# A change to a kernel

A Trainium2 kernel in Tile. Each change is traced through the code before it is run; then its result is given, and at the end why.

## The inputs

From the reference program:

~~~python
D_MODEL = 1024
BATCH = 1
SEQ = 512
DEPTH = 2
DEC_BATCH = 8
DEC_SEQ = 1
PAST_LEN = 1024
PAGE_SIZE = 128
N_A = DEPTH // 2
N_B = DEPTH - N_A
MEM_TOKENS = 256
MEM_HEADS = 4
MEM_W = D_MODEL // 4
MEM_HD = MEM_W // MEM_HEADS
MIX_MAIN = D_MODEL - MEM_W
RET_HEADS = 6
RET_HD = MIX_MAIN // RET_HEADS
RET_CHUNK = 128
SWA_HEADS = 12
SWA_KV_HEADS = 4
SWA_HD = MIX_MAIN // SWA_HEADS
WINDOW = 128
D_FF = 4 * D_MODEL
EPS = 1e-6
kernel_name = 'yoco_retention_swa_sink_memory_decoder'
F32 = jnp.float32
_drawn_inputs = setup_inputs
def setup_inputs(seed: int = 0) -> dict:
    key = jax.random.key(seed)
    ks = jax.random.split(key, 24)
    nrm = lambda k, shape, s: s * jax.random.normal(k, shape, jnp.float32)
    gain = lambda k, shape: 1.0 + 0.02 * jax.random.normal(k, shape, jnp.float32)
    return {
        'x_prompt': nrm(ks[0], (BATCH, SEQ, D_MODEL), 1.0),
        'x_sample': nrm(ks[1], (DEC_BATCH, DEC_SEQ, D_MODEL), 1.0),
        'cache_mem_k': nrm(ks[2], (DEPTH, DEC_BATCH, MEM_TOKENS, MEM_HEADS, MEM_HD), 1.0),
        'cache_mem_v': nrm(ks[3], (DEPTH, DEC_BATCH, MEM_TOKENS, MEM_HEADS, MEM_HD), 1.0),
        'state_ret': nrm(ks[4], (N_A, DEC_BATCH, RET_HEADS, RET_HD, RET_HD), 0.3),
        'cache_swa_k': nrm(ks[5], (DEC_BATCH, WINDOW, SWA_KV_HEADS, SWA_HD), 1.0),
        'cache_swa_v': nrm(ks[6], (DEC_BATCH, WINDOW, SWA_KV_HEADS, SWA_HD), 1.0),
        'mem_prompt': nrm(ks[7], (BATCH, MEM_TOKENS, D_MODEL), 1.0),
        'norm_mix': gain(ks[8], (DEPTH, D_MODEL)),
        'w_in_a': nrm(ks[9], (N_A, D_MODEL, 4 * MIX_MAIN + MEM_W), D_MODEL ** -0.5),
        'w_out_a': nrm(ks[10], (N_A, MIX_MAIN + MEM_W, D_MODEL), (MIX_MAIN + MEM_W) ** -0.5),
        'w_in_b': nrm(ks[11], (N_B, D_MODEL, MIX_MAIN + MEM_W), D_MODEL ** -0.5),
        'w_out_b': nrm(ks[12], (N_B, MIX_MAIN + MEM_W, D_MODEL), (MIX_MAIN + MEM_W) ** -0.5),
        'attn_sinks': nrm(ks[13], (N_B, SWA_HEADS), 1.0),
        'norm_mem': gain(ks[14], (DEPTH, D_MODEL)),
        'w_mem_kv': nrm(ks[15], (DEPTH, D_MODEL, 2 * MEM_W), D_MODEL ** -0.5),
        'norm_kv': gain(ks[16], (D_MODEL,)),
        'w_kv': nrm(ks[17], (D_MODEL, 2 * SWA_KV_HEADS * SWA_HD), D_MODEL ** -0.5),
        'norm_mlp': gain(ks[18], (DEPTH, D_MODEL)),
        'w_up': nrm(ks[19], (DEPTH, D_MODEL, D_FF), D_MODEL ** -0.5),
        'w_down': nrm(ks[20], (DEPTH, D_FF, D_MODEL), D_FF ** -0.5),
        'norm_final': gain(ks[21], (D_MODEL,)),
    }
def setup_inputs(seed=0):
    import zlib
    import numpy as np
    out = dict(_drawn_inputs(seed))
    spreads = {}
    factors = {'attn_sinks': 2.854, 'norm_mem': 2.773, 'norm_kv': 7.772, 'norm_final': 7.513}
    for name, (base, spread) in spreads.items():
        noise = np.random.default_rng([zlib.crc32(name.encode()), seed]).standard_normal(out[name].shape)
        drawn = base * np.exp(spread * noise) if base else spread * noise
        out[name] = jnp.asarray(drawn.astype(out[name].dtype))
    for name, factor in factors.items():
        out[name] = (out[name] * factor).astype(out[name].dtype)
    return out
~~~

## The kernel

This version passes the check below. Parts that the changes do not touch are left out, as marked.

~~~python
import itertools
import math
from contextlib import ExitStack, contextmanager
import numpy as np
import concourse.bacc as bacc
import concourse.bass as bass
import concourse.tile as tile
from concourse import mybir
from concourse.bass_utils import run_bass_kernel_spmd
F32 = mybir.dt.float32
F32R = mybir.dt.float32r
I32 = mybir.dt.int32
AF = mybir.ActivationFunctionType
ALU = mybir.AluOpType
AX = mybir.AxisListType
P = 128
D = 1024
KT = D // P
T = 512
NB = 8
TT = T + NB
HALVES = (slice(0, T // 2), slice(T // 2, TT))
EVEN = TT // 2
MEM = 256
RH = 6
NCH = T // P
SH = 12
FFG = 8
FK = 4
EPS = 1e-6
NEG = -1e30
DK = P ** -0.5
SCALE = 64 ** -0.5
RS = -8192.0
ROLE_7 = ('mm', 'mm', 'ws')
BUFS_F = dict(blk=2, u=5, t=5, ws=2)
WINO = ("wwwwwwww", "wwwwwwwo")
ZIP = 2
ORDER_F = "uudddd"
ROLE_D = ('wt', 'ws', 'ot')
ENG_HT = "vvvvvvvv"
ENG_HL = "pvpvpppppvvppp"
ENG_UL = "vvvvvvvv"
ENG_DW = "pppvvpvv"
ENG_DL = "vppvvppv"
ENG_T = "vvvp"
ENG_L = "vvpppvp"
ENG_R = dict(a='ppppvppv', m='pppppppv', f='pppppppv', b='vvvvvpvv', y='vppppppv')
ENG_B = "pvvvvvvv"
ENG_W = "pvppppvp"
BUFS_W = dict(wr=3, wh=3, wl=3)
BUFS_A = dict(blk=2, qkv=6, wp=2, wpT=2, qw=1, kvs=1, ld=5)
BANKS = dict(mm=3, ws=2, wt=2, ot=1)
ORDER_A = "mhhhmhhhshkkhshkhshshkkkakhaakghhaghhhggghg"
ROLE_W = "ws"
BUFS_B = dict(blk=2, wp=4, wpT=6, ld=5)
TAIL_P = (3, 5, 7)
STORES = ((1, 3, 5, 7), (0, 2, 4, 7))
KEEP = 4
POOL_W = (1, 4, 5)
POOL_N = (0, 1)
ORDER_B = "kasakkskasqqsaqwqwqwqWWooSSSoSowWoWoo"
def alibi_slopes(n):
    def pow2(m):
        start = 2.0 ** (-8.0 / m)
        return [start ** (i + 1) for i in range(m)]
    if math.log2(n).is_integer():
        s = pow2(n)
    else:
        c = 2 ** int(math.floor(math.log2(n)))
        s = pow2(c) + pow2(2 * c)[0::2][: n - c]
    return np.asarray(s, np.float32)
SLOPES = alibi_slopes(SH)
LOG_G = np.log1p(-(2.0 ** (-5.0 - np.arange(RH)))).astype(np.float32)
G1 = [float(x) for x in np.exp(LOG_G)]
GC = [float(x) for x in np.exp(np.float32(P) * LOG_G)]
def head_of(blk, half):
    return 6 * (blk // 3) + 3 * half + blk % 3
GAINS = ("mix0", "mix1", "mem0", "mem1", "kv", "mlp0", "mlp1", "final")
def constants():
# ... lines 81 to 99 left out
CONSTS = constants()
def build(tc, d, o):
    nc = tc.nc
    with ExitStack() as ctx:
        pool = lambda name, bufs, **kw: ctx.enter_context(tc.tile_pool(name=name, bufs=bufs, **kw))
        cp = pool("cp", 1)
        wp = pool("wp", 1)
# ... lines 107 to 111 left out
        now = {}
        @contextmanager
        def phase(name, **tags):
            with tc.tile_pool(name=name, bufs=1) as w:
                now["w"], now["tags"] = w, tags
                yield
        def ps(name, role):
            return pp.tile([P, 512], F32, name=name, tag=role, bufs=banks[role])
        def half(name, dt=F32, shape=None):
            return hp.tile(shape or [P, 4, TT], dt, name=name, tag="half")
        def blk(name, shape=None, tag="blk", dt=F32):
            return now["w"].tile(shape or [P, TT], dt, name=name, tag=tag, bufs=now["tags"][tag])
        def ld(name, shape):
            return blk(name, shape, "ld")
        def engine(choice, i, turn=0):
            return nc.gpsimd if choice[len(choice) // 2 * (turn % 2) + i] == "p" else nc.vector
        def small(name, shape, tag=None):
            return sp.tile(shape, F32, name=name, tag=tag or name)
        f = lambda ap: ap.bitcast(F32)
        v2 = lambda ap: ap.rearrange("p (a b) -> p a b", a=2)
        class Pair:
            def __init__(self, name):
                self.name, self.t = name, {}
            def _at(self, part, kt):
                k = part, kt // 4
                if k not in self.t:
                    self.t[k] = half(f"{self.name}{part}{kt // 4}", F32R)
                return self.t[k][:, kt % 4, :]
            def hi(self, kt, sl=slice(0, TT), rows=slice(0, P)):
                return self._at("h", kt)[rows, sl]
            def lo(self, kt, sl=slice(0, TT), rows=slice(0, P)):
                return self._at("l", kt)[rows, sl]
            def put(self, kt, src, sl=slice(0, TT), rows=slice(0, P), eng=nc.vector):
                nc.scalar.copy(out=self.hi(kt, sl, rows), in_=src)
                eng.tensor_sub(out=self.lo(kt, sl, rows), in0=src, in1=f(self.hi(kt, sl, rows)))
        gains = cp.tile([P, len(GAINS), KT], F32, name="gains")
        sinks = cp.tile([P, SH + 1], F32, name="sinks")
        xs = cp.tile([P, KT, TT], F32, name="xs")
        x = [xs[:, kt, :] for kt in range(KT)]
        nc.sync.dma_start(out=gains, in_=d["gains"])
        def const(group, get):
            n = sum(a.shape[1] for a in CONSTS[group].values())
            t = get([P, n], F32, name=group)
            nc.sync.dma_start(out=t, in_=d[group])
            out, i = [], 0
            for a in CONSTS[group].values():
                out.append(t[:, i:i + a.shape[1]])
                i += a.shape[1]
            return out
        ident, ones = const("c", cp.tile)
        def gain(name, kt):
            return gains[:, GAINS.index(name), kt:kt + 1]
        def chunk(src, n, name, place=None, eng=nc.vector, by=None):
            raw = wp.tile([P, n], F32, name=f"{name}r", tag="wr", bufs=BUFS_W["wr"])
            wh, wl = place or (wp.tile([P, n], F32R, name=f"{name}{i}", tag=f"w{i}", bufs=BUFS_W[f"w{i}"]) for i in "hl")
            def fill(s=slice(0, n)):
                nc.sync.dma_start(out=raw[:, s], in_=src[:, s])
                if by:
                    w = raw.rearrange("p (k c) -> p k c", k=KT)
                    nc.gpsimd.tensor_tensor(out=w, in0=w, in1=gains[:, GAINS.index(by), :].unsqueeze(2).to_broadcast([P, KT, n // KT]),
                                            op=ALU.mult)
                nc.scalar.copy(out=wh[:, s], in_=raw[:, s])
                eng.tensor_sub(out=wl[:, s], in0=raw[:, s], in1=f(wh[:, s]))
            return (wh, wl), fill
        def weights(*args, **kw):
            w, fill = chunk(*args, **kw)
            fill()
            return w
        def part(name, s, role="mm"):
            return ps(f"{name}{s}", role)[:, :HALVES[s].stop - HALVES[s].start]
        def product(t, w, act, b, s, order, nb, k):
            wh, wl = w
            for kt in order:
                ws = slice((b * len(k) + kt) * P, (b * len(k) + kt + 1) * P)
                for m, (w, a) in enumerate(((wh, act.hi), (wh, act.lo), (wl, act.hi))):
                    nc.tensor.matmul(t, w[:, ws], a(kt, HALVES[s]), start=kt == k[0] and m == 0, stop=kt == k[-1] and m == 2)
        def project(src, act, name, order=range(KT), nb=1, by=None):
            w = weights(src, len(order) * nb * P, name, by=by)
            for b in range(nb):
                for s, ts in enumerate(HALVES):
                    t = part(f"{name}{b}", s)
                    product(t, w, act, b, s, order, nb, order)
                    yield b, ts, t
        def split(a, kt, g):
            nc.scalar.mul(out=a.hi(kt), in_=x[kt], mul=gain(g, kt))
            nc.vector.scalar_tensor_tensor(
                out=a.lo(kt), in0=x[kt], scalar=gain(g, kt), in1=f(a.hi(kt)), op0=ALU.mult, op1=ALU.subtract)
        def cut(op, j, src, eng):
            h, l = op[:, 0, j, :], op[:, 1, j, :]
            nc.scalar.copy(out=h, in_=src)
            eng.tensor_sub(out=l, in0=src, in1=f(h))
        def operands(name, g, scale):
            op, first = {}, {}
            left, right = slice(0, EVEN), slice(EVEN, TT)
            def combine(i, j, x0, x1, alu):
                t = blk(f"{name}t{i}{j}", [P, EVEN], "t")
                engine(ENG_T, (5, 7, 6, 4).index(i)).tensor_tensor(out=t, in0=x0, in1=x1, op=alu)
                put(i, j, t)
                return t
            def put(i, j, src):
                if i not in op:
                    op[i] = half(f"{name}{i}", F32R, [P, 2, FK, EVEN])
                cut(op[i], j, src, engine(ENG_L, i - 1))
            for kt in range(KT):
                j = kt % FK
                y = blk(f"{name}xg{kt}", tag="u")
                nc.vector.scalar_tensor_tensor(out=y, in0=x[kt], scalar=gain(g, kt), in1=scale, op0=ALU.mult, op1=ALU.mult)
                if kt < FK:
                    first[j] = y
                    put(1, j, y[:, left])
                    combine(5, j, y[:, right], y[:, left], ALU.subtract)
                else:
                    b11, b12, b21, b22 = first[j][:, left], first[j][:, right], y[:, left], y[:, right]
                    t = combine(7, j, b22, b12, ALU.subtract)
                    t = combine(6, j, t, b11, ALU.add)
                    put(3, j, b22)
                    combine(4, j, b21, t, ALU.subtract)
                    put(2, j, b21)
            return op
        def times(t, w, op, more=False):
            nj = op.shape[2]
            for j in range(nj):
                c = slice(j * P, j * P + P)
                for m, (i, a) in enumerate(((0, 0), (0, 1), (1, 0))):
                    nc.tensor.matmul(t, w[i][:, c], op[:, a, j, :], start=not more and j == 0 and m == 0,
                                     stop=j == nj - 1 and m == 2, skip_group_check=more)
        def seven(src, op, u, name, turn):
            n = FK * P
            raw = [wp.tile([P, KT * P], F32, name=f"{name}r{i}", tag="wr", bufs=BUFS_W["wr"]) for i in range(2)]
            for i in range(2):
                nc.sync.dma_start(out=raw[i], in_=src[i])
            a11, a12, a21, a22 = (raw[i][:, j * n:j * n + n] for i in range(2) for j in range(2))
            ws = {}
            def parts(ids, t):
                h, l = (wp.tile([P, KT * P], F32R, name=f"{name}{i}{ids[0]}", tag=f"w{i}", bufs=BUFS_W[f"w{i}"]) for i in "hl")
                c = slice(0, len(ids) * n)
                nc.scalar.copy(out=h[:, c], in_=t)
                engine(ENG_UL, (1, 5, 3, 4).index(ids[0]), turn).tensor_sub(out=l[:, c], in0=t, in1=f(h[:, c]))
                for i, k in enumerate(ids):
                    ws[k] = h[:, i * n:i * n + n], l[:, i * n:i * n + n]
            def total(i, x0, x1, alu):
                engine(ENG_W, i, turn).tensor_tensor(out=s[i], in0=x0, in1=x1, op=alu)
            add, sub = ALU.add, ALU.subtract
            v, copy = nc.vector, nc.scalar.copy
            c11, c12, c21, c22 = (u[i][:, j * EVEN:j * EVEN + EVEN] for i in range(2) for j in range(2))
            ta, tb, tc_ = (ps(f"{name}{i}", r)[:, :EVEN] for i, r in zip("abc", ROLE_7))
            st = [blk(f"{name}s{i}", [P, 2 * n], "ws") for i in range(2)]
            s = [st[i][:, j * n:j * n + n] for i in range(2) for j in range(2)]
            parts((1, 2), raw[0])
            total(0, a21, a22, add)
            total(1, s[0], a11, sub)
            parts((5, 6), st[0])
            times(ta, ws[1], op[1])
            copy(out=c11, in_=ta)
            times(tb, ws[5], op[5])
            copy(out=c22, in_=tb)
            total(2, a12, s[1], sub)
            total(3, a11, a21, sub)
            parts((3, 7), st[1])
            times(ta, ws[6], op[6], True)
            copy(out=c12, in_=ta)
            times(tb, ws[3], op[3], True)
            v.tensor_add(out=c12, in0=tb, in1=c12)
            times(ta, ws[7], op[7], True)
            v.tensor_add(out=c22, in0=ta, in1=c22)
            parts((4,), a22)
            times(tc_, ws[2], op[2])
            v.tensor_add(out=c11, in0=tc_, in1=c11)
            times(ta, ws[4], op[4], True)
            copy(out=c21, in_=ta)
        def rsqrt(out, v):
            n = list(v.shape)
# ... lines 284 to 296 left out
        class Rms:
            def __init__(self, n, cw, name, tag, direct=False):
                self.n, self.cw, self.name, self.tag, self.direct = n, cw, name, tag, direct
                self.sums = [blk(f"{name}acc", [P, n], tag)]
            def add(self, kt, src):
                acc = self.sums[0]
                sq = acc if kt == 0 else blk(f"{self.name}sq{kt}", [P, self.n], self.tag)
                nc.scalar.square(out=sq, in_=src)
                if kt == KT - 1 and self.direct:
                    self.sums.append(sq)
                elif kt:
                    engine(ENG_R[self.name[0]], 0 if self.direct else kt).tensor_add(out=acc, in0=acc, in1=sq)
            def finish(self, before=None):
                n, cw, name = self.n, self.cw, self.name
                nch = n // cw
                t = ps(f"{name}ms", "ot")
                for i in range(nch):
                    for j, sq in enumerate(self.sums):
                        nc.tensor.matmul(t[:cw, i:i + 1], sq[:, i * cw:i * cw + cw], ones[:, 0:1],
                                         start=j == 0, stop=j == len(self.sums) - 1)
                v, y = small(f"rv{nch}", [cw, nch]), small(f"ry{nch}", [cw, nch])
                nc.vector.tensor_scalar(out=v, in0=t[:cw, 0:nch], scalar1=1.0 / D, scalar2=EPS, op0=ALU.mult, op1=ALU.add)
                if before is not None:
                    z = small(f"rz{nch}", [cw, nch])
                    nc.vector.tensor_mul(out=z, in0=before, in1=before)
                    nc.vector.scalar_tensor_tensor(out=v, in0=z, scalar=RS ** -2, in1=v, op0=ALU.mult, op1=ALU.mult)
                rsqrt(y, v)
                r = rp.tile([P, n], F32, name=f"{name}r", tag="rms")
                per = 512 // cw
                for i in range(0, nch, per):
                    k = min(per, nch - i)
                    t = ps(f"{name}mt{i}", "wt")
                    for m in range(k):
                        nc.tensor.transpose(t[:, m * cw:m * cw + cw], y[:, i + m:i + m + 1].to_broadcast([cw, P]),
                                            ident[:cw, :cw])
                    nc.scalar.mul(out=r[:, i * cw:(i + k) * cw], in_=t[:, :k * cw], mul=1.0 / RS)
                return y, r
        def rms(name, tag="blk"):
            m = Rms(TT, TT // 5, name, tag)
            for kt in range(KT):
                m.add(kt, x[kt])
            return m
        def evac(out, ts, t, r, scale=1.0):
            nc.vector.scalar_tensor_tensor(out=out[:, ts], in0=t, scalar=scale, in1=r[:, ts], op0=ALU.mult, op1=ALU.mult)
        def normed(m, jobs):
            y, r = m.finish()
            for out, scale in jobs:
                nc.vector.scalar_tensor_tensor(out=out, in0=out, scalar=scale, in1=r, op0=ALU.mult, op1=ALU.mult)
            now["norm"] = y, r
            return r
        def first(m, jobs, scale=1.0, by=None):
            for src, act, name, out in jobs:
                for _, ts, t in project(src, act, name, by=by):
                    nc.scalar.copy(out=out[:, ts], in_=t)
            return normed(m, [(j[-1], scale) for j in jobs])
        def residual(mb, ts, t):
            nc.vector.tensor_add(out=x[mb][:, ts], in0=t, in1=x[mb][:, ts])
        memkv, memx, ca, cb = {}, {}, {}, {}
        def mem_load():
            t = half("memx", shape=[P, KT, MEM])
            nc.sync.dma_start(out=t, in_=d["memT"])
            memx["x"] = [t[:, kt, :] for kt in range(KT)]
        def mem_rms():
            m = Rms(MEM, P, "mem", "qkv")
            for kt in range(KT):
                m.add(kt, memx["x"][kt])
            rt, r = m.finish()
            memx["rt"] = now["w"].tile([P, 2], F32, name="mem_rt")
            memx["r"] = now["w"].tile([P, MEM], F32, name="mem_r")
            nc.vector.tensor_scalar(out=memx["rt"], in0=rt, scalar1=1.0 / RS, scalar2=None, op0=ALU.mult)
            nc.vector.tensor_copy(out=memx["r"], in_=r)
        def mem_kv(l):
# ... lines 369 to 378 left out
            kT = keep.tile([P, 2, MEM], F32, name=f"memk{l}")
            v = keep.tile([P, 2, MEM], F32, name=f"memv{l}")
# ... lines 381 to 411 left out
                        s = ps(f"ms{l}{bl}{hh}{qp}", "ws").rearrange("p (b m) -> p b m", b=2)
# ... lines 413 to 424 left out
                    pv = ps(f"mo{l}{bl}{hh}", "ot")
                    for mh in range(2):
                        t = ps(f"mt{l}{bl}{hh}{mh}", "wt")
# ... lines 428 to 435 left out
        def mem_sample(l, qm, out):
            qdm = now["w"].tile([P, 2, NB, 32], F32, name="qdm")
# ... lines 438 to 443 left out
                s = ps(f"ss{l}{g}", "ws")[:, 0:MEM]
# ... lines 445 to 457 left out
                t = ps(f"st{l}{g}", "wt")[:, 0:MEM]
# ... lines 459 to 462 left out
                ov = ps(f"sv{l}{g}", "ot")[:, 0:MEM]
# ... lines 464 to 471 left out
                tv = ps(f"sx{l}{g}", "wt")[:, 0:MEM].rearrange("p (l j c) -> p l j c", l=2, j=4)
# ... lines 473 to 482 left out
        def retention(h, q, k, v, out):
# ... lines 484 to 486 left out
                t = ps(f"rt{h}{i}", "wt")
# ... lines 488 to 497 left out
            t = ps(f"rs{h}", "ws")
# ... lines 499 to 504 left out
            t = ps(f"rk{h}", "ws")
            for n in range(NCH):
                nc.tensor.matmul(t[:, n * P:n * P + P], ktok[:, n, :], vtok[:, n, :], start=True, stop=True)
            S = blk(f"S{h}", [P, NCH, P], "wpT")
# ... lines 509 to 517 left out
                t = ps(f"rb{h}{g}", "wt").rearrange("p (b e) -> p b e", e=P)
# ... lines 519 to 528 left out
            NG = NCH + 2
            to, ts = ps(f"ro{h}", "ot"), ps(f"rp{h}", "ws")
# ... lines 531 to 552 left out
            tx, ty = ps(f"rx{h}", "wt"), ps(f"ry{h}", "wt")
# ... lines 554 to 564 left out
                ot = ps(f"wo{kb}{qb}", "ot")
# ... lines 566 to 568 left out
                    s = [ps(f"ws{g}{qb}{i}", role if i else "ws").rearrange("p (b m) -> p b m", b=2) for i in range(2)]
# ... lines 570 to 595 left out
                        t = ps(f"wt{g}{qb}{kk}", "wt")
# ... lines 597 to 605 left out
        def win_sample(q, kT, vs, out):
# ... lines 607 to 616 left out
            for g in range(2):
                s = ps(f"wss{g}", "ws")[:, 0:P + 1]
# ... lines 619 to 632 left out
                sk = sinks[:, SH:SH + 1]
                nc.vector.tensor_reduce(out=m, in_=p, axis=AX.X, op=ALU.max)
                nc.vector.tensor_max(out=m, in0=m, in1=sk)
                nc.vector.tensor_scalar(out=nm, in0=m, scalar1=-1.0, scalar2=None, op0=ALU.mult)
# ... lines 637 to 640 left out
                nc.vector.tensor_scalar(out=p, in0=p, scalar1=sm, scalar2=None, op0=ALU.mult)
                yield
                t = ps(f"wst{g}", "wt")
                nc.tensor.transpose(t[:, 0:P], p[:, 0:P], ident)
                nc.tensor.transpose(t[0:NB, P:2 * P], p[:, P:P + 1].to_broadcast([P, NB]), ident)
                pT = blk(f"wspT{g}", [P, P], "wpT")
                nc.scalar.copy(out=pT, in_=t[:, 0:P])
                pn = small("wpn", [NB, P])
                nc.vector.tensor_mul(out=pn, in0=t[0:NB, P:2 * P], in1=cb["msk"][0:NB, g, :])
                ov = ps(f"wso{g}", "ot")[:, 0:MEM]
                nc.tensor.matmul(ov, pn, vn, start=True, stop=False, skip_group_check=True)
                for j in range(4):
                    if j % 2 == 0:
                        b0 = 4 * g + j
                        vc = ld(f"vwc{b0}", [P, 2, MEM])
                        nc.sync.dma_start(out=vc, in_=d["swa_v"][:, b0:b0 + 2])
                        nc.gpsimd.dma_start(out=o["swa_vs"][0:P - 1, b0:b0 + 2], in_=vc[1:P])
                    nc.tensor.matmul(ov[32 * j:32 * j + 32, :], pT[:, 32 * j:32 * j + 32], vc[:, j % 2, :],
                                     start=False, stop=j == 3, tile_position=(0, 32 * j), skip_group_check=True)
                osb = blk(f"wsosb{g}", [P, MEM], "wp")
                nc.scalar.copy(out=osb, in_=ov)
                tv = ps(f"wsx{g}", "wt")[:, 0:MEM].rearrange("p (l j c) -> p l j c", l=2, j=4)
                for kb in range(2):
                    nc.tensor.transpose(tv[:, kb], osb[:, kb * P:kb * P + P], ident)
# ... lines 665 to 668 left out
                        nc.vector.tensor_copy(out=res[r, i, :], in_=tv[r, i // 3, :, head_of(i, hh)])
                for i in range(6):
                    out.put(i, res[:, i, :], slice(T + 4 * g, T + 4 * g + 4))
                yield
        def mlp(l, last):
            before, scale = now["norm"]
            op = operands(f"f{l}", f"mlp{l}", scale)
            m = rms(f"f{l}")
            r = []
            def up(g, wino):
                places = room[7 * (g % 2):]
                if wino:
                    hid = {i + 1: places[i].rearrange("p (a j c) -> p a j c", a=2, j=FK // 2) for i in range(7)}
                else:
                    hid = Pair("")
                    for i, k in enumerate("hl"):
                        hid.t[k, 0] = pairs[2 * (g % 2) + i].rearrange("p (k c) -> p k c", k=FK)
                for n in range(FK // 2):
                    u = [blk(f"u{l}{g}{n}{i}", tag="u") for i in range(2)]
                    seven([d["w_up"][l, g * FK + n + i * FK // 2] for i in range(2)], op, u, f"u{l}{g}{n}", n)
                    if not r:
                        r.append(m.finish(before)[1])
                    for i in range(2):
                        nc.vector.scalar_tensor_tensor(out=u[i], in0=u[i], scalar=0.0, in1=r[0], op0=ALU.max, op1=ALU.mult)
                        nc.scalar.square(out=u[i], in_=u[i])
                    if wino:
                        factors(f"hid{l}{g}", hid, n, [u[i][:, j * EVEN:j * EVEN + EVEN] for i in range(2) for j in range(2)])
                    else:
                        for i in range(2):
                            hid.put(n + i * FK // 2, u[i])
                    yield
                return hid
            def factors(name, hid, j, b):
                def put(i, src):
                    cut(hid[i], j, src, engine(ENG_HL, i - 1, j))
                def combine(i, x0, x1, alu):
                    t = blk(f"{name}t{i}{j}", [P, EVEN], "t")
                    engine(ENG_HT, (5, 7, 6, 4).index(i), j).tensor_tensor(out=t, in0=x0, in1=x1, op=alu)
                    put(i, t)
                    return t
                put(1, b[0])
                combine(5, b[1], b[0], ALU.subtract)
                t = combine(7, b[3], b[1], ALU.subtract)
                t = combine(6, t, b[0], ALU.add)
                put(3, b[3])
                combine(4, b[2], t, ALU.subtract)
                put(2, b[2])
            def down(g, hid, wino):
                if wino:
                    for n in range(0, KT // 2, ZIP):
                        yield from zipped([down_wino(g, n + i, hid) for i in range(ZIP)])
                        yield
                        yield
                    return
                for n in range(KT // 2):
                    for b, ts, t in project(d["w_down"][l, g, n], hid, f"d{l}{g}{n}", range(FK), 2):
                        residual(2 * n + b, ts, t)
                    yield
            def down_wino(g, n, hid):
                name, q = f"d{l}{g}{n}", KT * P // 4
                raw, s = wp.tile([P, KT * P], F32, name=f"{name}r", tag="wr", bufs=BUFS_W["wr"]), blk(f"{name}s", [P, KT * P], "ws")
                nc.sync.dma_start(out=raw, in_=d["w_down"][l, g, n])
                at = lambda t, i, k=1: t[:, i * q:i * q + k * q]
                ws = {}
                def parts(*jobs):
                    h, l = (wp.tile([P, KT * P], F32R, name=f"{name}{i}{jobs[0][0][0]}", tag=f"w{i}", bufs=BUFS_W[f"w{i}"]) for i in "hl")
                    k = 0
                    for ids, t, e in jobs:
                        w = len(ids)
                        nc.scalar.copy(out=at(h, k, w), in_=t)
                        engine(ENG_DL, e, n).tensor_sub(out=at(l, k, w), in0=t, in1=f(at(h, k, w)))
                        for i in ids:
                            ws[i] = at(h, k), at(l, k)
                            k += 1
                def total(i, x0, x1, alu):
                    engine(ENG_DW, i, n).tensor_tensor(out=at(s, i), in0=x0, in1=x1, op=alu)
                total(0, at(raw, 2), at(raw, 3), ALU.add)
                total(1, at(s, 0), at(raw, 0), ALU.subtract)
                total(2, at(raw, 1), at(s, 1), ALU.subtract)
                total(3, at(raw, 0), at(raw, 2), ALU.subtract)
                parts(((1, 2), at(raw, 0, 2), 0), ((5, 6), at(s, 0, 2), 1))
                parts(((3, 7), at(s, 2, 2), 2), ((4,), at(raw, 3), 3))
                ta, tb, tc_ = (ps(f"{name}{i}", r)[:, :EVEN] for i, r in zip("abc", ROLE_D))
                for t, i, more, b, c in ((ta, 1, False, 0, 0), (tb, 5, False, 1, 1), (ta, 6, True, 0, 1), (tb, 3, True, 0, 1),
                                         (ta, 7, True, 1, 1), (tc_, 2, False, 0, 0), (ta, 4, True, 1, 0)):
                    times(t, ws[i], hid[i], more)
                    xq = x[2 * n + b][:, c * EVEN:c * EVEN + EVEN]
                    nc.vector.tensor_add(out=xq, in0=t, in1=xq)
                    yield
            def zipped(gens):
                for _ in itertools.zip_longest(*gens):
                    pass
                return
                yield
            def down_last(g, hid):
                ws = []
                for n in range(KT // 2):
                    t = half(f"dw{n}", F32R, [P, 2, FK * 2 * P])
                    ws.append(weights(d["w_down"][l, g, n], FK * 2 * P, f"d{l}{g}{n}", [t[:, 0], t[:, 1]]))
                norm = iter(())
                for s, ts in enumerate(HALVES):
                    n = ts.stop - ts.start
                    m = Rms(n, n // 4, f"y{s}", "t", s == 1)
                    for mb in range(KT):
                        t = part(f"d{l}{g}{mb}", s)
                        product(t, ws[mb // 2], hid, mb % 2, s, range(FK), 2, range(FK))
                        residual(mb, ts, t)
                        m.add(mb, x[mb][:, ts])
                        nc.scalar.mul(out=x[mb][:, ts], in_=x[mb][:, ts], mul=gain("final", mb))
                        next(norm, None)
                    norm = final(m, s, ts)
                for _ in norm:
                    pass
            def steps(g):
                hids[g] = yield from up(g, WINO[l][g] == "w")
            n = FK * EVEN
            low = [half(f"hid{l}{i}", F32R, [P, 2 * n]) for i in range(4)]
            high = now["w"].tile([P, 6 * n], F32R, name=f"hid{l}")
            pairs = low[:2] + [high[:, i * 2 * n:(i + 1) * 2 * n] for i in range(2)]
            room = [low[i // 2][:, i % 2 * n:(i % 2 + 1) * n] for i in range(7)]
            room += [high[:, i * n:(i + 1) * n] for i in range(6)] + [low[3][:, n:]]
            hids = {}
            for _ in steps(0):
                pass
            for g in range(1, FFG):
                run(ORDER_F, u=steps(g), d=down(g - 1, hids[g - 1], WINO[l][g - 1] == "w"))
            if last:
                down_last(FFG - 1, hids[FFG - 1])
            else:
                for _ in down(FFG - 1, hids[FFG - 1], WINO[l][FFG - 1] == "w"):
                    pass
        def run(order, **work):
            for w in order:
                next(work[w], None)
            for w in work.values():
                for _ in w:
                    pass
        def layer_a():
            idle = blk("idle", [P, 512], "qkv").bitcast(mybir.dt.bfloat16)[:, 0:512]
            nc.vector.memset(idle, 0.0)
            t = ps("idle", "ot")
            for _ in range(10):
                nc.tensor.matmul(t, idle[:, 0:P], idle, start=True, stop=True)
            nc.scalar.activation(out=idle[:, 0:1], in_=idle[:, 0:1], func=AF.Exp)
            orq = [half(f"orq{i}") for i in range(2)]
            oret = [orq[h // 4][:, h % 4, :] for h in range(RH)]
            qm = [orq[1][:, 2 + i, :] for i in range(2)]
            out = Pair("oa")
            a = Pair("a")
            chunks = [chunk(d["w_in_a"][i], D, f"qm{i}") for i in range(2)]
            acc = {(i, s): part(f"qm{i}", s, "ws" if i and s else "mm") for i in range(2) for s in range(2)}
            for kt in range(KT):
                if kt % 2 == 0:
                    for _, fill in chunks:
                        fill(slice(kt * P, kt * P + 2 * P))
                nc.sync.dma_start(out=x[kt], in_=d["xT"][:, kt, :])
                split(a, kt, "mix0")
                for (i, s), t in acc.items():
                    product(t, chunks[i][0], a, 0, s, [kt], 1, range(KT))
            m = Rms(TT, TT // 5, "a", "qkv")
            for kt in range(KT):
                m.add(kt, x[kt])
            for (i, s), t in acc.items():
                nc.scalar.copy(out=qm[i][:, HALVES[s]], in_=t)
            r = normed(m, [(q, SCALE) for q in qm])
            decay, wq, ca["wk"] = const("ca", now["w"].tile)
            ca["decay"] = decay.rearrange("p (h q) -> p h q", h=RH)
            ca["wq"] = wq.rearrange("p (h q) -> p h q", h=RH)
            nc.sync.dma_start(out=sinks, in_=d["sinks"])
            def heads():
                for h in range(RH):
                    qkv = [blk(f"{s}{h}", tag="qkv") for s in "qkv"]
                    for i in range(3):
                        for _, ts, t in project(d["w_in_a"][2 + 3 * h + i], a, f"qkv{h}{i}"):
                            evac(qkv[i], ts, t, r)
                        if i < 2:
                            yield
                    retention(h, *qkv, oret[h])
                    yield
            def gate(h):
                gt = blk(f"gt{h}")
                for _, ts, t in project(d["w_in_a"][20 + h], a, f"ga{h}"):
                    evac(gt, ts, t, r, 0.5)
                th = blk(f"th{h}")
                nc.scalar.activation(out=th, in_=gt, func=AF.Tanh)
                nc.vector.scalar_tensor_tensor(out=gt, in0=th, scalar=1.0, in1=gt, op0=ALU.add, op1=ALU.mult)
                nc.vector.tensor_mul(out=gt, in0=gt, in1=oret[h])
                out.put(h, gt)
            def memory():
                mem_load()
                yield
                mem_rms()
                yield
# ... lines 862 to 866 left out
        def layer_b():
# ... lines 868 to 894 left out
                        t = ps(f"vtokp{n}", "wt")
# ... lines 896 to 903 left out
            def project_q(i):
                for _, ts, t in project(d["w_in_b"][i], b, f"qb{i}", by="mix1"):
                    evac(q[i], ts, t, r, SCALE)
# ... lines 907 to 909 left out
            ahead = []
            def project_out(mb, s):
                if s == 0:
                    t = half(f"obw{mb}", F32R, [P, 2, KT * P]) if mb < KEEP else None
                    ahead.append(weights(*src(mb), t if t is None else [t[:, 0], t[:, 1]], nc.gpsimd if mb in POOL_W else nc.vector))
                t = part(f"ob{mb}", s)
                product(t, ahead[mb], out, 0, s, order, 1, order)
                residual(mb, HALVES[s], t)
# ... lines 918 to 926 left out
        def final(m, s, ts):
            r = m.finish()[1]
            for kt in range(KT):
                y = x[kt][:, ts]
                (nc.vector if s and kt not in TAIL_P else nc.gpsimd).tensor_mul(out=y, in0=y, in1=r)
                if kt in STORES[s]:
                    k = slice(max((i for i in STORES[s] if i < kt), default=-1) + 1, kt + 1)
                    nc.sync.dma_start(out=o["yT"][:, k, ts], in_=xs[:, k, ts])
                yield
        with phase("A", **BUFS_A):
            layer_a()
        with phase("FA", **BUFS_F):
            mlp(0, False)
        with phase("B", **BUFS_B):
            layer_b()
        with phase("FB", **BUFS_F):
            mlp(1, True)
OUTS = {
    "yT": (P, KT, TT), "ret_p": (P, RH, P), "ret_s": (P, RH, NB, P), "swa_kp": (P, 2, P), "swa_vp": (P, MEM),
    "swa_ks": (P, 2, NB, P), "swa_vs": (P, NB, MEM), "mem_k": (2, P, 2, MEM), "mem_v": (2, P, 2, MEM),
}
def _fm(a):
    return a.T.reshape(-1, P, a.shape[0]).transpose(1, 0, 2)
def _tiles(w, n=P):
    k, m = w.shape
    return w.reshape(k // P, P, m // n, n).transpose(2, 1, 0, 3).reshape(m // n, P, -1)
def kernel(**inputs):
    i = {k: np.asarray(v) for k, v in inputs.items()}
    heads = [head_of(b, s) for b in range(6) for s in range(2)]
    cols = np.concatenate([np.arange(64 * h, 64 * h + 64) for h in heads] + [np.arange(768, 1024)])
    blocks_a = [24, 25] + [j * 6 + h for h in range(RH) for j in range(3)] + list(range(18, 24))
    g = {"mix0": i["norm_mix"][0], "mix1": i["norm_mix"][1], "mem0": i["norm_mem"][0], "mem1": i["norm_mem"][1],
# ... lines 959 to 963 left out
    arrays = {
        **{n: np.concatenate(list(c.values()), axis=1) for n, c in CONSTS.items()},
        "gains": np.stack([g[n].reshape(KT, P) for n in GAINS]).transpose(2, 0, 1),
        "sinks": sinks,
        "xT": np.concatenate([_fm(i["x_prompt"][0]), _fm(i["x_sample"][:, 0])], axis=2),
        "memT": _fm(i["mem_prompt"][0]),
        "w_in_a": _tiles(i["w_in_a"][0])[blocks_a],
        "w_out_a": _tiles(i["w_out_a"][0]),
        "w_in_b": _tiles(i["w_in_b"][0][:, cols]),
        "w_out_b": _tiles(i["w_out_b"][0][cols]),
        "w_kv": _tiles(i["w_kv"]),
        "w_mem_kv": np.stack([np.concatenate([_tiles(w[:, :MEM]), *(_tiles(h, MEM) for h in np.split(w[:, MEM:], 2))])
                              for w in i["w_mem_kv"]]),
        "w_up": np.stack([_tiles(w) for w in i["w_up"]]),
        "w_down": np.stack([np.stack([np.concatenate([_tiles(h)[b::2] for b in range(2)], axis=2) for h in np.split(w, FFG)])
                            for w in i["w_down"]]),
        "mem_k": i["cache_mem_k"].reshape(2, NB, MEM, 2, P).transpose(0, 4, 1, 3, 2),
        "mem_v": i["cache_mem_v"].reshape(2, NB, 2, P, MEM).transpose(0, 3, 1, 2, 4),
        "S0": i["state_ret"][0].transpose(2, 1, 0, 3),
        "swa_k": i["cache_swa_k"].reshape(NB, P, 2, P).transpose(3, 2, 0, 1),
        "swa_v": i["cache_swa_v"].reshape(NB, P, MEM).transpose(1, 0, 2),
    }
    nc = bacc.Bacc("TRN2", target_bir_lowering=False, num_devices=1)
    feed, d, o = {}, {}, {}
    for n, a in arrays.items():
        feed[f"in_{n}"] = np.ascontiguousarray(a)
        d[n] = nc.dram_tensor(f"in_{n}", a.shape, F32, kind="ExternalInput").ap()
    for n, s in OUTS.items():
        o[n] = nc.dram_tensor(f"out_{n}", s, F32, kind="ExternalOutput").ap()
    with tile.TileContext(nc, schedule_with_timeline_sim=True) as tc:
        build(tc, d, o)
    res = run_bass_kernel_spmd(nc, [feed], core_ids=[0]).results[0]
    z = {n: np.asarray(res[f"out_{n}"]) for n in OUTS}
    y = z["yT"].transpose(2, 1, 0).reshape(TT, D)
    return (
        np.ascontiguousarray(y[:T]).reshape(1, T, D),
# ... lines 1000 to 1010 left out
~~~

## The check

Each version is built for the chip and then run in the instruction-level simulator with its race detector on. The run must end, and the outputs must be finite and agree with the reference within bounds. A version can fail by a data race, a semaphore race, a deadlock, NaN or inf, wrong values, a read of memory that it has not written, or a refusal by the build. The simulator fills memory that was never written with NaN and refuses most reads of bytes that still belong to an earlier tile. Tile gives a tile its slot at its first write; tiles of one tag take their slots in the order in which the code first writes them, while other ready work may be reordered; a deadlock over slots is found when the kernel is built.

## Change 1, to the kernel above

~~~diff
--- before.py
+++ after.py
@@ -25,24 +25,19 @@
 RH = 6
 NCH = T // P
 SH = 12
-FFG = 8
-FK = 4
+FFG = 4
+FK = 8
+UK = KT // 2
 EPS = 1e-6
 NEG = -1e30
 DK = P ** -0.5
 SCALE = 64 ** -0.5
 RS = -8192.0
 ROLE_7 = ('mm', 'mm', 'ws')
-BUFS_F = dict(blk=2, u=5, t=5, ws=2)
-WINO = ("wwwwwwww", "wwwwwwwo")
-ZIP = 2
-ORDER_F = "uudddd"
-ROLE_D = ('wt', 'ws', 'ot')
-ENG_HT = "vvvvvvvv"
-ENG_HL = "pvpvpppppvvppp"
+BUFS_F = dict(blk=2, u=4, t=5, ws=2)
+ROLE_D = ('wt', 'ot')
+ORDER_F = "uddudduddudd"
 ENG_UL = "vvvvvvvv"
-ENG_DW = "pppvvpvv"
-ENG_DL = "vppvvppv"
 ENG_T = "vvvp"
 ENG_L = "vvpppvp"
 ENG_R = dict(a='ppppvppv', m='pppppppv', f='pppppppv', b='vvvvvpvv', y='vppppppv')
@@ -210,13 +205,13 @@
                 return t
             def put(i, j, src):
                 if i not in op:
-                    op[i] = half(f"{name}{i}", F32R, [P, 2, FK, EVEN])
+                    op[i] = half(f"{name}{i}", F32R, [P, 2, UK, EVEN])
                 cut(op[i], j, src, engine(ENG_L, i - 1))
             for kt in range(KT):
-                j = kt % FK
+                j = kt % UK
                 y = blk(f"{name}xg{kt}", tag="u")
                 nc.vector.scalar_tensor_tensor(out=y, in0=x[kt], scalar=gain(g, kt), in1=scale, op0=ALU.mult, op1=ALU.mult)
-                if kt < FK:
+                if kt < UK:
                     first[j] = y
                     put(1, j, y[:, left])
                     combine(5, j, y[:, right], y[:, left], ALU.subtract)
@@ -236,7 +231,7 @@
                     nc.tensor.matmul(t, w[i][:, c], op[:, a, j, :], start=not more and j == 0 and m == 0,
                                      stop=j == nj - 1 and m == 2, skip_group_check=more)
         def seven(src, op, u, name, turn):
-            n = FK * P
+            n = UK * P
             raw = [wp.tile([P, KT * P], F32, name=f"{name}r{i}", tag="wr", bufs=BUFS_W["wr"]) for i in range(2)]
             for i in range(2):
                 nc.sync.dma_start(out=raw[i], in_=src[i])
@@ -675,103 +670,37 @@
             op = operands(f"f{l}", f"mlp{l}", scale)
             m = rms(f"f{l}")
             r = []
-            def up(g, wino):
-                places = room[7 * (g % 2):]
-                if wino:
-                    hid = {i + 1: places[i].rearrange("p (a j c) -> p a j c", a=2, j=FK // 2) for i in range(7)}
-                else:
-                    hid = Pair("")
-                    for i, k in enumerate("hl"):
-                        hid.t[k, 0] = pairs[2 * (g % 2) + i].rearrange("p (k c) -> p k c", k=FK)
-                for n in range(FK // 2):
+            def up(g, hid):
+                for n in range(0, FK, 2):
                     u = [blk(f"u{l}{g}{n}{i}", tag="u") for i in range(2)]
-                    seven([d["w_up"][l, g * FK + n + i * FK // 2] for i in range(2)], op, u, f"u{l}{g}{n}", n)
+                    seven([d["w_up"][l, g * FK + n + i] for i in range(2)], op, u, f"u{l}{g}{n}", n // 2)
                     if not r:
                         r.append(m.finish(before)[1])
                     for i in range(2):
                         nc.vector.scalar_tensor_tensor(out=u[i], in0=u[i], scalar=0.0, in1=r[0], op0=ALU.max, op1=ALU.mult)
                         nc.scalar.square(out=u[i], in_=u[i])
-                    if wino:
-                        factors(f"hid{l}{g}", hid, n, [u[i][:, j * EVEN:j * EVEN + EVEN] for i in range(2) for j in range(2)])
-                    else:
-                        for i in range(2):
-                            hid.put(n + i * FK // 2, u[i])
+                        hid.put(n + i, u[i])
                     yield
-                return hid
-            def factors(name, hid, j, b):
-                def put(i, src):
-                    cut(hid[i], j, src, engine(ENG_HL, i - 1, j))
-                def combine(i, x0, x1, alu):
-                    t = blk(f"{name}t{i}{j}", [P, EVEN], "t")
-                    engine(ENG_HT, (5, 7, 6, 4).index(i), j).tensor_tensor(out=t, in0=x0, in1=x1, op=alu)
-                    put(i, t)
-                    return t
-                put(1, b[0])
-                combine(5, b[1], b[0], ALU.subtract)
-                t = combine(7, b[3], b[1], ALU.subtract)
-                t = combine(6, t, b[0], ALU.add)
-                put(3, b[3])
-                combine(4, b[2], t, ALU.subtract)
-                put(2, b[2])
-            def down(g, hid, wino):
-                if wino:
-                    for n in range(0, KT // 2, ZIP):
-                        yield from zipped([down_wino(g, n + i, hid) for i in range(ZIP)])
-                        yield
-                        yield
-                    return
-                for n in range(KT // 2):
-                    for b, ts, t in project(d["w_down"][l, g, n], hid, f"d{l}{g}{n}", range(FK), 2):
-                        residual(2 * n + b, ts, t)
+            def down(g, hid):
+                for mb in range(KT):
+                    w = weights(d["w_down"][l, g, mb], FK * P, f"d{l}{g}{mb}")
+                    for s, ts in enumerate(HALVES):
+                        t = part(f"d{l}{g}{mb}", s, ROLE_D[s])
+                        product(t, w, hid, 0, s, range(FK), 1, range(FK))
+                        residual(mb, ts, t)
                     yield
-            def down_wino(g, n, hid):
-                name, q = f"d{l}{g}{n}", KT * P // 4
-                raw, s = wp.tile([P, KT * P], F32, name=f"{name}r", tag="wr", bufs=BUFS_W["wr"]), blk(f"{name}s", [P, KT * P], "ws")
-                nc.sync.dma_start(out=raw, in_=d["w_down"][l, g, n])
-                at = lambda t, i, k=1: t[:, i * q:i * q + k * q]
-                ws = {}
-                def parts(*jobs):
-                    h, l = (wp.tile([P, KT * P], F32R, name=f"{name}{i}{jobs[0][0][0]}", tag=f"w{i}", bufs=BUFS_W[f"w{i}"]) for i in "hl")
-                    k = 0
-                    for ids, t, e in jobs:
-                        w = len(ids)
-                        nc.scalar.copy(out=at(h, k, w), in_=t)
-                        engine(ENG_DL, e, n).tensor_sub(out=at(l, k, w), in0=t, in1=f(at(h, k, w)))
-                        for i in ids:
-                            ws[i] = at(h, k), at(l, k)
-                            k += 1
-                def total(i, x0, x1, alu):
-                    engine(ENG_DW, i, n).tensor_tensor(out=at(s, i), in0=x0, in1=x1, op=alu)
-                total(0, at(raw, 2), at(raw, 3), ALU.add)
-                total(1, at(s, 0), at(raw, 0), ALU.subtract)
-                total(2, at(raw, 1), at(s, 1), ALU.subtract)
-                total(3, at(raw, 0), at(raw, 2), ALU.subtract)
-                parts(((1, 2), at(raw, 0, 2), 0), ((5, 6), at(s, 0, 2), 1))
-                parts(((3, 7), at(s, 2, 2), 2), ((4,), at(raw, 3), 3))
-                ta, tb, tc_ = (ps(f"{name}{i}", r)[:, :EVEN] for i, r in zip("abc", ROLE_D))
-                for t, i, more, b, c in ((ta, 1, False, 0, 0), (tb, 5, False, 1, 1), (ta, 6, True, 0, 1), (tb, 3, True, 0, 1),
-                                         (ta, 7, True, 1, 1), (tc_, 2, False, 0, 0), (ta, 4, True, 1, 0)):
-                    times(t, ws[i], hid[i], more)
-                    xq = x[2 * n + b][:, c * EVEN:c * EVEN + EVEN]
-                    nc.vector.tensor_add(out=xq, in0=t, in1=xq)
-                    yield
-            def zipped(gens):
-                for _ in itertools.zip_longest(*gens):
-                    pass
-                return
-                yield
             def down_last(g, hid):
                 ws = []
-                for n in range(KT // 2):
-                    t = half(f"dw{n}", F32R, [P, 2, FK * 2 * P])
-                    ws.append(weights(d["w_down"][l, g, n], FK * 2 * P, f"d{l}{g}{n}", [t[:, 0], t[:, 1]]))
+                for mb in range(KT):
+                    t = half(f"dw{mb}", F32R, [P, 2, FK * P])
+                    ws.append(weights(d["w_down"][l, g, mb], FK * P, f"d{l}{g}{mb}", [t[:, 0], t[:, 1]]))
                 norm = iter(())
                 for s, ts in enumerate(HALVES):
                     n = ts.stop - ts.start
                     m = Rms(n, n // 4, f"y{s}", "t", s == 1)
                     for mb in range(KT):
                         t = part(f"d{l}{g}{mb}", s)
-                        product(t, ws[mb // 2], hid, mb % 2, s, range(FK), 2, range(FK))
+                        product(t, ws[mb], hid, 0, s, range(FK), 1, range(FK))
                         residual(mb, ts, t)
                         m.add(mb, x[mb][:, ts])
                         nc.scalar.mul(out=x[mb][:, ts], in_=x[mb][:, ts], mul=gain("final", mb))
@@ -779,23 +708,21 @@
                     norm = final(m, s, ts)
                 for _ in norm:
                     pass
-            def steps(g):
-                hids[g] = yield from up(g, WINO[l][g] == "w")
-            n = FK * EVEN
-            low = [half(f"hid{l}{i}", F32R, [P, 2 * n]) for i in range(4)]
-            high = now["w"].tile([P, 6 * n], F32R, name=f"hid{l}")
-            pairs = low[:2] + [high[:, i * 2 * n:(i + 1) * 2 * n] for i in range(2)]
-            room = [low[i // 2][:, i % 2 * n:(i % 2 + 1) * n] for i in range(7)]
-            room += [high[:, i * n:(i + 1) * n] for i in range(6)] + [low[3][:, n:]]
-            hids = {}
-            for _ in steps(0):
+            high = now["w"].tile([P, 4, 4, TT], F32R, name=f"hid{l}")
+            def room(g):
+                hid = Pair(f"hid{l}{g}")
+                if g % 2:
+                    hid.t.update({(part, i): high[:, 2 * j + i] for j, part in enumerate("hl") for i in range(2)})
+                return hid
+            hids = [room(g) for g in range(FFG)]
+            for _ in up(0, hids[0]):
                 pass
             for g in range(1, FFG):
-                run(ORDER_F, u=steps(g), d=down(g - 1, hids[g - 1], WINO[l][g - 1] == "w"))
+                run(ORDER_F, u=up(g, hids[g]), d=down(g - 1, hids[g - 1]))
             if last:
                 down_last(FFG - 1, hids[FFG - 1])
             else:
-                for _ in down(FFG - 1, hids[FFG - 1], WINO[l][FFG - 1] == "w"):
+                for _ in down(FFG - 1, hids[FFG - 1]):
                     pass
         def run(order, **work):
             for w in order:
@@ -975,15 +902,14 @@
         "w_mem_kv": np.stack([np.concatenate([_tiles(w[:, :MEM]), *(_tiles(h, MEM) for h in np.split(w[:, MEM:], 2))])
                               for w in i["w_mem_kv"]]),
         "w_up": np.stack([_tiles(w) for w in i["w_up"]]),
-        "w_down": np.stack([np.stack([np.concatenate([_tiles(h)[b::2] for b in range(2)], axis=2) for h in np.split(w, FFG)])
-                            for w in i["w_down"]]),
+        "w_down": np.stack([np.stack([_tiles(h) for h in np.split(w, FFG)]) for w in i["w_down"]]),
         "mem_k": i["cache_mem_k"].reshape(2, NB, MEM, 2, P).transpose(0, 4, 1, 3, 2),
         "mem_v": i["cache_mem_v"].reshape(2, NB, 2, P, MEM).transpose(0, 3, 1, 2, 4),
         "S0": i["state_ret"][0].transpose(2, 1, 0, 3),
         "swa_k": i["cache_swa_k"].reshape(NB, P, 2, P).transpose(3, 2, 0, 1),
         "swa_v": i["cache_swa_v"].reshape(NB, P, MEM).transpose(1, 0, 2),
     }
-    nc = bacc.Bacc("TRN2", target_bir_lowering=False, num_devices=1)
+    nc = bacc.Bacc("TRN2", target_bir_lowering=False, num_devices=1, dynamic_dma_scratch_size=8192)
     feed, d, o = {}, {}, {}
     for n, a in arrays.items():
         feed[f"in_{n}"] = np.ascontiguousarray(a)
~~~

### Trace

1. The hunks in order.
 - Constants: `FFG` 8→4, `FK` 4→8, new `UK = KT // 2` = 4. `BUFS_F` u goes 5→4, `ROLE_D` becomes ('wt', 'ot'), and `ORDER_F` has 4 u and 8 d. The Winograd-down tables are gone.
 - `operands`: `FK` becomes `UK` in the shape, in `j` and in the test.
 - `seven`: `n = UK * P`.
 - `up`/`down`: `up` fills a `Pair`; `factors`, `down_wino` and `zipped` are removed; `down` is a plain product per `mb`.
 - `down_last`: eight `half` tiles `dw{mb}` in place of four.
 - Hidden storage: `high` is [P, 4, 4, TT], `room(g)` returns a `Pair`, and even groups take `half` slots.
 - Host: `w_down` is laid out as 4 groups of 8 tiles.
 - `Bacc` gets `dynamic_dma_scratch_size=8192`.

2. Names. Does any printed line still use a removed name? `WINO`, `ZIP`, `ENG_HT`, `ENG_HL`, `ENG_DW` and `ENG_DL` were read only in the removed functions. `zipped` was local to `mlp`. `itertools` stays imported, and being unused does no harm. Closed for the printed lines.

3. `operands` shapes. `UK` = 4, so `op[i]` is [P, 2, 4, 260] F32R = 8320 bytes, the same as [P, 4, TT] = 4·520·4 = 8320. In `times`, `nj = op.shape[2]` = 4, and the weight part is `n = UK * P` = 512 columns, which is four 128-column slices. The operand indices are unchanged.

4. Slots of tag "u" in `operands`. The line is `y = blk(f"{name}xg{kt}", tag="u")`, and `blk` passes `bufs=now["tags"][tag]`, now 4.
 - kt=0: y0 is written to slot 0; `first[0] = y`; reads by `put(1, 0, ...)` and `combine(5, 0, ...)`.
 - kt=1, 2, 3: y1, y2 and y3 take slots 1, 2 and 3, kept as `first[1..3]`.
 - kt=4: `kt < UK` is false and j=0. y4's first write is `nc.vector.scalar_tensor_tensor(out=y, in0=x[kt], ...)`, which needs a slot. All four are held.

5. Can one of the four be released before y4 is written? A release waits for all accessors of the tile.
 - y0 is read at kt=4 by `combine(7, j, b22, b12, ALU.subtract)` with b12 = `first[0][:, right]`, and then by `combine(6, j, t, b11, ALU.add)` with b11 = `first[0][:, left]`.
 - b22 is `y[:, right]` of y4, so the first of these reads needs y4 written. The second needs `t` from the first.
 - y1 is read with y5, y2 with y6 and y3 with y7. Those three tiles are first written after y4, as tiles of one tag are first written in code order.

6. Does reordering or another tag give a way out? The reads that release y0 depend on data of y4, so no reordering moves them ahead of y4's write. Tag "u" has its own four slots, and the tags `t`, `ws` and `blk` lend none. The cycle is y4's write → release of y0..y3 → combine reading y0 and y4 → y4's write. With `u=5` the fifth slot took y4, `combine` ran, y0 was freed, and y5 took its slot. The kernel therefore needs five slots here, and the change gives four. This is met in phase FA, at `mlp(0, False)`, on every schedule.

7. The "u" demand in `up`, apart from `operands`. Each trip takes two tiles of [P, TT], written in `seven` and last read by `hid.put`. Four slots hold two trips, so the reduction fits that loop alone. It does not undo step 6, because `operands` runs first.

8. SBUF space. `high` was 6·1040·4 = 24960 bytes and is now 4·4·520·4 = 33280, which is +8320. One "u" tile less is −2080. If the scratch falls from the 16 KiB that the Trainium skill's SBUF page gives for the descriptor carveout to 8192, that is −8192. The net is −1952, so phase F does not grow against the passing version. Whether 8 KiB of scratch holds the printed Pool-queue DMA of `vc[1:P]` is not shown, but nothing printed refuses it.

9. `half` slots. `op` takes 7 and an even group takes 4 (h0, h1, l0, l1), 11 in all. Before it was 7 plus `low`'s 4, also 11. Group 2's four are first written in the run with g=2, after `down(0)` was fully emitted in the run with g=1, and their predecessors' readers do not depend on group 2. `down_last` takes eight: `op`'s seven and hid2's four have no reader that depends on `dw`, and hid3 lies in `high`. Closed by `if g % 2: hid.t.update(...)`.

10. `high` reuse by groups 1 and 3. Keys (part, i) map to `high[:, 2 * j + i]`, that is h to 0, 1 and l to 2, 3; `_at` then indexes `kt % 4`. Group 3's writes follow `down(1)` reads in the g=2 run, and Tile tracks the write-after-read on that one tile.

11. Indices and layout. `w_up[l, g * FK + n + i]` ends at 3·8+6+1 = 31 of 32 tiles. `w_down` per layer is 4 splits of (1024, 1024), each `_tiles` to (8, P, 1024). `product` with nb=1, b=0 reads columns kt·128 to kt·128+128, matching `_tiles`' inner order. Accumulation starts at kt=0, m=0 and stops at kt=7, m=2.

12. PSUM in `down`: `part(..., ROLE_D[s])` uses tag `wt` (2 banks) and `ot` (1 bank), each [:, :256] or [:, :264], one open group per bank, evacuated by `residual` on VectorE, an engine allowed to read PSUM. Operands are legal.

13. Weighing. Layout, space, PSUM and `half` slots close. The remaining fault is the ring of steps 4 to 6: five `u` tiles must be alive together at kt=4, with four slots. It does not depend on data or timing, and slot assignment happens at build, before any simulation. The forecast is a deadlock over slots, found when the kernel is built.

Verdict before the run: it deadlocks (chance of passing: 3 in 100).

### Result

The version deadlocked.

~~~text
DeadlockException: Deadlock detected!
Tile f0xg4_3691 (needed by I-3692, InstTensorScalarPtr from kernel.py::213) is waiting for a slot of tag 'u' of pool 'FA' (bufs=4); all of that tag's slots are held by f0xg0_3657, f0xg1_3667, f0xg2_3675, f0xg3_3683.
Tile u004r0_4092 (needed by I-4094, InstDMACopy from kernel.py::237) is waiting for a slot of tag 'wr' of pool 'wp' (bufs=3); all of that tag's slots are held by u000r1_3795, u002r0_3962, u002r1_3963.
Tile u000h4_3884 (needed by I-3886, InstTensorCopy from kernel.py::243) is waiting for a slot of tag 'wh' of pool 'wp' (bufs=3); all of that tag's slots are held by u000h1_3803, u000h3_3841, u000h5_3809.
If the tiles on a line above must be live at the same time, raise bufs= for their tag or give some of them another tag.
  line 919, in kernel: with tile.TileContext(nc, schedule_with_timeline_sim=True) as tc:
~~~

## Trying a fix

Steps 4 to 6 found this: `f0xg4` waits for tag 'u' (bufs=4), whose slots `f0xg0` to `f0xg3` hold. The `wr` and `wh` lines are the queue behind it. Visiting kt as 0, 4, 1, 5 and so on keeps `u=4` and adds no space.

~~~diff
--- before.py
+++ after.py
@@ -208,5 +208,5 @@
                     op[i] = half(f"{name}{i}", F32R, [P, 2, UK, EVEN])
                 cut(op[i], j, src, engine(ENG_L, i - 1))
-            for kt in range(KT):
+            for kt in (j + i for j in range(UK) for i in (0, UK)):
                 j = kt % UK
                 y = blk(f"{name}xg{kt}", tag="u")
~~~

Each `first[j]` now meets its partner at once, so two `u` tiles live together and four slots hold two pairs. The `op` tiles keep their first-write order 1, 5, 7, 6, 3, 4, 2, and each pair writes four `t` tiles against five slots. SBUF use is unchanged by the patch. What remains is what the deadlock hid: the 8192-byte scratch under Pool-queue DMAs, some likely in left-out lines, and the new hidden storage. A pass is likely. Chance of passing: 86 in 100.

The patched version passed the check.

The run confirms that four `u` slots suffice in the new visiting order and that the hidden layout and scratch size pass the check; the patched version was not run on a chip. The patch cures the fault and keeps the whole change, giving up only the order in which `operands` visits `kt`. Raising `u` in `BUFS_F` back to 5 would also break this ring, at 2080 bytes more per partition; that version was not run, and whether it fits in SBUF is not shown. The forecast's Pool-queue DMAs in left-out lines were a guess, and marked as one.

## Why change 1 failed

The rule comes from the check's text and from how Tile releases slots: a tile takes its slot at its first write and holds it until every accessor is done, so a tag needs as many slots as it has tiles that must be alive together. Before the change the same visiting order stood in `operands`, and the fifth slot of `u=5` protected it.

On a chip. The build stops while the instructions are being ordered, so no program exists and nothing reaches a chip.

The trace in hindsight. The forecast of a deadlock was right, and steps 4 to 6 decided it. The count of five in step 6 belongs to the order in which `kt` runs from 0 to 7, as the patched version shows by passing with four. Step 7 rightly kept `up` apart, since two tiles per trip fit four slots. Step 2 is false in one detail: `ZIP` was read in `down`, and `WINO` also in the body of `mlp`, neither of which is removed. The diff rewrites those lines, so its conclusion for the printed lines holds.

Recounted: 24960 and 33280 bytes for `high`, −2080 for one `u` tile, net −1952 under the assumed 16 KiB; 31 as the last `w_up` tile; 256 and 264 columns. The patched version keeps these figures, and its pass shows that the new layout, the `ROLE_D` banks and the `half` reuse pass the simulator. Step 8 rested on a scratch default that the printed code does not show.

To carry over. When a change lowers the `bufs` of a tag, count every loop that draws on that tag, not only the rewritten one: if kept tiles, here those in `first`, are first released by an operation that also reads the next tile of the same tag, the tag needs at least one slot more than the tiles kept, or some of the tiles need another tag, or the loop has to visit its tiles so that fewer are kept.
